# A change to a kernel

A Trainium2 kernel in Tile. Each change is traced through the code before it is run; then its result is given, and at the end why.

## The inputs

From the reference program:

~~~python
D_MODEL = 1024
BATCH = 1
SEQ = 256
DEPTH = 2
GRID_W = 64
CTX_LEN = 256
HEAD_DIM = 64
A_Q_HEADS = 16
A_KV_HEADS = 4
A_GROUP = A_Q_HEADS // A_KV_HEADS
WINDOW = 128
BLOCK = 128
B_HEADS = D_MODEL // (2 * HEAD_DIM)
N_EXPERTS = 16
N_GROUPS = 4
GROUP_SIZE = N_EXPERTS // N_GROUPS
TOP_K = 2
GROUP_SCORE_K = 2
D_EXPERT = D_MODEL // 2
ROPE_THETA = 10000.0
N_A_LAYERS = (DEPTH + 1) // 2
N_B_LAYERS = DEPTH // 2
DEEPNORM_ALPHA = (2 * DEPTH) ** 0.25
DEEPNORM_BETA = (8 * DEPTH) ** -0.25
LN_EPS = 1e-6
SUBLN_EPS = 1e-5
NEG_INF = -1e30
ATTN_SCALE = HEAD_DIM ** -0.5
kernel_name = "hybrid_swa_diffattn_sharedrouter_moe_dit"
F32 = jnp.float32
_drawn_inputs = setup_inputs
def setup_inputs(seed: int = 0) -> dict:
    key = jax.random.key(seed)
    ks = jax.random.split(key, 22)
    def nrm(k, shape, scale):
        return jax.random.normal(k, shape, F32) * scale
    D = D_MODEL
    qa = A_Q_HEADS * HEAD_DIM
    kva = A_KV_HEADS * HEAD_DIM
    dq = B_HEADS * 2 * HEAD_DIM
    return {
        "x": nrm(ks[0], (BATCH, SEQ, D), 1.0),
        "c": nrm(ks[1], (BATCH, D), 1.0),
        "ctx": nrm(ks[2], (BATCH, CTX_LEN, D), 1.0),
        "c_ctx": nrm(ks[3], (D,), 1.0),
        "w_ada": nrm(ks[4], (DEPTH, D, 6 * D), 0.5 * D ** -0.5),
        "b_ada": nrm(ks[5], (DEPTH, 6 * D), 0.02),
        "wqkv_a": nrm(ks[6], (N_A_LAYERS, D, qa + 2 * kva), D ** -0.5),
        "wo_a": nrm(ks[7], (N_A_LAYERS, qa, D), qa ** -0.5 * DEEPNORM_BETA),
        "sink_a": nrm(ks[8], (N_A_LAYERS, A_Q_HEADS), 0.5),
        "wqkv_b": nrm(ks[9], (N_B_LAYERS, D, 3 * dq), D ** -0.5),
        "wo_b": nrm(ks[10], (N_B_LAYERS, dq, D), dq ** -0.5 * DEEPNORM_BETA),
        "lambda_b": nrm(ks[11], (N_B_LAYERS, 4, HEAD_DIM), 0.1),
        "subln_b": 1.0 + nrm(ks[12], (N_B_LAYERS, 2 * HEAD_DIM), 0.02),
        "ln_attn_g": 1.0 + nrm(ks[13], (DEPTH, D), 0.02),
        "ln_attn_b": nrm(ks[14], (DEPTH, D), 0.02),
        "ln_ffn_g": 1.0 + nrm(ks[15], (DEPTH, D), 0.02),
        "ln_ffn_b": nrm(ks[16], (DEPTH, D), 0.02),
        "w_router": nrm(ks[17], (D, N_EXPERTS), D ** -0.5),
        "router_bias": nrm(ks[18], (N_EXPERTS,), 0.01),
        "w_gate": nrm(ks[19], (DEPTH, N_EXPERTS, D, D_EXPERT), D ** -0.5),
        "w_up": nrm(ks[20], (DEPTH, N_EXPERTS, D, D_EXPERT), D ** -0.5),
        "w_down": nrm(ks[21], (DEPTH, N_EXPERTS, D_EXPERT, D), D_EXPERT ** -0.5 * DEEPNORM_BETA),
    }
def setup_inputs(seed=0):
    import zlib
    import numpy as np
    out = dict(_drawn_inputs(seed))
    spreads = {}
    factors = {'b_ada': 3.048,
     'sink_a': 43.319,
     'lambda_b': 5.329,
     'subln_b': 113.424,
     'router_bias': 2.817}
    for name, (base, spread) in spreads.items():
        noise = np.random.default_rng([zlib.crc32(name.encode()), seed]).standard_normal(out[name].shape)
        drawn = base * np.exp(spread * noise) if base else spread * noise
        out[name] = __import__('jax').numpy.asarray(drawn.astype(out[name].dtype))
    for name, factor in factors.items():
        out[name] = (out[name] * factor).astype(out[name].dtype)
    return out
~~~

## The kernel

This version passes the check below. Parts that the changes do not touch are left out, as marked.

~~~python
import math
from contextlib import ExitStack
import concourse.bass as bass
import concourse.tile as tile
from concourse import mybir
from concourse.bass import ds
from concourse._compat import with_exitstack
FT = mybir.dt.float32
FR = mybir.dt.float32r
BF = mybir.dt.bfloat16
I32 = mybir.dt.int32
AF = mybir.ActivationFunctionType
OP = mybir.AluOpType
AX = mybir.AxisListType
D = 1024
NT = 4
ALPHA = 4.0 ** 0.25
LAM_INIT = 0.8 - 0.6 * math.exp(-0.3)
NEG = -1e30
BIG = 4096
SCALE = 0.125
C_ID, C_TRI, C_ONE, C_M0, C_M1 = 0, 128, 256, 384, 512
C_HALF = 642
C_V = 643
C_E512 = 651
C_L = 667
# ... lines 27 to 30 left out
C_COS = 956
C_SIN = 1084
C_LOW = 1212
C_QM2 = 1340
NCON = 1341
NPAR = 561
@with_exitstack
def backbone(ctx: ExitStack, tc: tile.TileContext, xin, cv, consts, params, w_ada, lnrows, wqkv_a, wo_a,
             wqkv_b, wo_b, w_gu, w_dn, out, dbg=None):
    nc = tc.nc
    RING, WMIX, WMOE, DEEP, EARLY = 5, 2, 2, 2, 1
    keep = ctx.enter_context(tc.tile_pool(name="keep", bufs=1))
    ring = ctx.enter_context(tc.tile_pool(name="ring", bufs=RING))
    psum = ctx.enter_context(tc.tile_pool(name="psum", bufs=2, space=bass.MemoryType.PSUM))
    small = ctx.enter_context(tc.tile_pool(name="small", bufs=4))
    BANKS = {"b": 6, "tp": 2}
    def bank(tag="b"):
        return psum.tile([128, 512], FT, tag=tag, name=tag, bufs=BANKS[tag])
    def after(i, first, reason, wait=True):
        kind = mybir.DependencyClass.Sync if wait else mybir.DependencyClass.NoSync
        tc.add_manual_dep(i.ins, first.ins.name, mybir.DependencyInfo(kind, mybir.DependencyReason.DATA), reason=reason)
    def show(name, ap):
        if dbg is not None and name in dbg:
            nc.gpsimd.dma_start(dbg[name], ap)
    stream = []
# ... lines 56 to 59 left out
    ORDER = [list(range(16)), [4 * g + i for i in (3, 2, 1, 0) for g in (3, 2, 1, 0)]]
    def experts(l):
        r = []
        for i, e in enumerate(ORDER[l]):
            r += [("gu", l, e, 0), ("gu", l, e, 1)]
            if i:
                r.append(("dn", l, ORDER[l][i - 1]))
        return r + [("dn", l, ORDER[l][15])]
# ... lines 68 to 73 left out
    ready = {}
    state = {"next": 0, "routed": False, "stop": 999, "behind": None}
    used, loads = {}, []
    pools = [[ring, RING, len(stream), None]]
    lent = {}
    def pump(most=99):
        while state["next"] < min(len(stream), state["stop"]) and most > 0:
            for p in pools:
                if p[1] and state["next"] < p[2]:
                    break
            else:
# ... lines 85 to 91 left out
            t = p[0].tile([128, 4096], FT, tag="w", name="w")[:, :src.shape[1]]
            if key[0] in ("gu", "dn") and key[1] == 1 and state["routed"]:
                e = key[2]
                if e not in used:
# ... lines 96 to 100 left out
            if state["behind"] is not None:
                tc.add_manual_dep(load.ins, state["behind"].ins.name,
                                  mybir.DependencyInfo(mybir.DependencyClass.Sync, mybir.DependencyReason.DATA),
                                  reason="more urgent transfers first")
                state["behind"] = None
            if len(loads) > DEEP:
                tc.add_manual_dep(load.ins, loads[-1 - DEEP].ins.name,
# ... lines 108 to 112 left out
    def weight(*key):
        return ready[key]
    def done(*key):
        del ready[key]
        lent.pop(key)[1] += 1
        pump()
    def widen(name, n, last):
        cm = tc.tile_pool(name=name, bufs=n, side="right")
        pools.append([cm.__enter__(), n, stream.index(last) + 1, cm])
        pump()
    def narrow():
        while len(pools) > 1:
            pools.pop()[3].__exit__(None, None, None)
    con = keep.tile([128, NCON], FT, name="con")
    hpools, opools = [tc.tile_pool(name="hpool0", bufs=1)], [tc.tile_pool(name="opool0", bufs=1)]
    H0, O0 = hpools[0].__enter__(), opools[0].__enter__()
    cvr = O0.tile([16, 128], FT, name="cvr", bufs=1)
    X = keep.tile([128, NT, D], FT, name="X")
    par = keep.tile([128, NPAR], FT, name="par")
# ... lines 132 to 152 left out
    mhalf = keep.tile([128, 1], FT, name="mhalf")
# ... lines 154 to 157 left out
    modc = keep.tile([128, 2, 2, 48], FT, name="modc")
    cst = O0.tile([128, 8, 32], FT, name="cst")
    nc.vector.memset(cst, 0.0)
    sl = O0.tile([16, 128], FT, name="sl", bufs=1)
# ... lines 162 to 167 left out
    lam = keep.tile([128, 8], FT, name="lam")
    lscr = O0.tile([128, 64], FT, name="lscr", bufs=1)
# ... lines 170 to 176 left out
    subg = keep.tile([128, 1], FT, name="subg")
    nc.vector.tensor_scalar(subg, colt[:, 128:129], 1.0 - LAM_INIT, None, op0=OP.mult)
    def ada(P, l, s):
# ... lines 180 to 186 left out
        tmp = P.tile([128, 512], FT, name="adat", bufs=1)
# ... lines 188 to 192 left out
        m = small.tile([128, 2, 4], FT, name="adam")
        nc.vector.tensor_reduce(m, p2.rearrange("p (j c r) -> p r j c", j=4, c=4)[:, 0:2], op=OP.add, axis=AX.X)
        nc.vector.tensor_add(modc[:, l, :, 4 * s:4 * s + 4], m, b[:, None, :].to_broadcast([128, 2, 4]))
    def mod_rows(P, l):
# ... lines 197 to 201 left out
        bt = small.tile([128, 2, 8], FT, name="bt", bufs=1)
# ... lines 203 to 207 left out
        mr = P.tile([96, 128], FT, name="mr", bufs=1)
        nc.vector.tensor_copy(mr, pt[:96, :128])
        nc.gpsimd.dma_start(modD[l], mr)
    def row_bcast(pool, l, v, z, name, eng=nc.gpsimd):
        t = pool.tile([128, D], FT, name=name, bufs=1)
        src = modD[l][48 * z + 8 * v:48 * z + 8 * v + 8, :].rearrange("a b -> (a b)")
        eng.dma_start(t, src[None, :].to_broadcast([128, D]))
        return t
    def mod_bcast(H, l, z):
        return [row_bcast(H, l, v, z, f"h{i}") for i, v in enumerate((2, 4, 3))]
    def first_rows(H, l):
        return mod_bcast(H, l, 0) + [ln_bcast(H, l, 0, "h3")]
    def features(H):
        t = [H.tile([128, D], FT, name=f"h{i}") for i in range(4)]
        return [t[c // 2][:, 512 * (c % 2):512 * (c % 2) + 512] for c in range(8)]
    def ln_bcast(pool, l, i, name, eng=nc.gpsimd):
        t = pool.tile([128, D], FT, name=name, bufs=1)
        eng.dma_start(t, lnrows[l, i:i + 1, :].to_broadcast([128, D]))
        return t
    def transposed(hT, c0, c1):
        for c in range(c0, c1):
            pt = bank("tp")
            for t in range(NT):
                nc.tensor.transpose(pt[:, 128 * t:128 * t + 128], X[:, t, 128 * c:128 * c + 128], ident)
            if c % 2:
                nc.vector.tensor_copy(hT[c], pt)
            else:
                nc.scalar.activation(hT[c], pt, AF.Copy)
    def halves(x, hi, lo):
        return (nc.scalar.activation(hi, x, AF.Copy),
                nc.vector.tensor_tensor(lo, x, hi.bitcast(FT), op=OP.subtract))
    def modulate(pool, H, xT, l, p0, p1, hi, lo):
        sc = small.tile([128, 2, 8], FT, name="sc1", bufs=2)
        nc.vector.tensor_scalar(sc[:, :, 2 * p0:2 * p1], modc[:, l, :, 8 + 2 * p0:8 + 2 * p1], 1.0, None, op0=OP.add)
        for p in range(p0, p1):
            h = pool.tile([128, 2, 512], FT, name="hm", bufs=2)
# ... lines 244 to 249 left out
            hi.append(pool.tile([128, 2, 512], FR, name=f"hi{p}", bufs=1))
            lo.append(H.tile([128, 2, 512], FR, name=f"h{p}", bufs=1))
            for i in range(2):
                halves(h[:, i, :], hi[p][:, i, :], lo[p][:, i, :])
    def project3(pool, ps, hi, lo, w, ts, k0=0, k1=8, between=None):
        steps = []
        for k in range(k0, k1):
            if between:
                between(k)
            wh = pool.tile([128, 512], FR, name="wh", bufs=2)
            wl = pool.tile([128, 512], FR, name="wl", bufs=2)
# ... lines 261 to 264 left out
            for t, p in zip(ts, ps):
                for j, wh, wl in steps:
                    for i, (x, y) in enumerate(((hi, wh), (lo, wh), (hi, wl))):
                        nc.tensor.matmul(p, x[j // 2][:, j % 2, 128 * t:128 * t + 128], y, start=j == 0 and i == 0,
                                         stop=j == 7 and i == 2)
            steps = []
    def rope(pool, ps, dst, t, nh, dup=1):
        cos = con[:, C_COS + 64 * t:C_COS + 64 * t + 64]
        sin = con[:, C_SIN + 64 * t:C_SIN + 64 * t + 64].rearrange("p (r b d) -> p r b d", r=2, b=2)
        t1 = pool.tile([128, 512], FT, name="rt1", bufs=2)
        t2 = pool.tile([128, 512], FT, name="rt2", bufs=1)
# ... lines 276 to 293 left out
    def rstd_of(var, eps, n, both=False):
        r = small.tile([128, n], FT, name="rstd")
        nc.vector.tensor_scalar(r, var, eps, None, op0=OP.add)
        r2 = small.tile([128, n], FT, name="rstd2")
        i = nc.gpsimd.tensor_tensor(r2, r, mhalf.to_broadcast([128, n]), op=OP.pow)
        return (r2, i) if both else r2
    def attention_a(A, H, qT):
        kk = [A.tile([128, 4, 512], FR, name=f"kk{i}", bufs=1) for i in range(2)]
        va = A.tile([128, NT, 256], FT, name="va", bufs=1)
        idr = A.tile([128, 128], FR, name="idr", bufs=1)
        nc.scalar.activation(idr, ident, AF.Copy)
        todo = list(rest)
        def next_ada(n=1):
            for _ in range(n):
                if todo:
                    _, l, s = todo.pop(0)
                    ada(A, l, s)
                    if s == 11:
                        mod_rows(A, l)
        with tc.tile_pool(name="proj", bufs=1) as P:
# ... lines 314 to 331 left out
            def keys(t):
                kd = qT[:, t, :256]
                ks = [P.tile([128, 512], FR, name="ks", bufs=2).rearrange("p (v a d) -> p v a d", v=4, a=2)
# ... lines 335 to 347 left out
            def between(s, k):
                if s == 0 and 0 < k < 5:
                    keys(k - 1)
                if k in (2, 4, 6):
                    next_ada()
# ... lines 353 to 363 left out
        with tc.tile_pool(name="core", bufs=1) as P:
            return heads_a(P, H, qT, kk, va, idr, next_ada, todo)
    def heads_a(P, H, qT, kk, va, idr, next_ada, todo):
        masks = P.tile([128, 3, 128], BF, name="masks", bufs=1)
        nc.vector.tensor_copy(masks[:, 0], ident)
        nc.vector.tensor_copy(masks[:, 1:3], con[:, C_M0:C_M0 + 256].rearrange("p (a b) -> p a b", a=2))
        def queries(c, t):
            qs = P.tile([128, 4, 2, 2, 64], FR, name="qs", bufs=1)
            qq = P.tile([128, 2, 4, 128], FR, name="qq", bufs=2)
# ... lines 373 to 384 left out
        class Unit:
            def __init__(self, n, qq, c, t, i):
                self.c, self.t, self.i, self.kv, self.qq = c, t, i, 2 * c + i, qq
                self.pr = [p[:, j, :] for p in [H.tile([128, 2, 512], FT, name=f"h{2 * (n % 2) + j}") for j in range(2)]
                           for j in range(2)]
                self.k0, self.nk = (0, 512) if t < 2 else (256, 256)
                self.mx = small.tile([128, 4], FT, name="mx")
                self.nm = small.tile([128, 4], FT, name="nm")
                self.dm = small.tile([128, 3, 4], FT, name="dm")
                self.pT = []
            def score(self, g):
                c, t, nk = self.c, self.t, self.nk
                ps = bank()
                for j in range(2):
                    nc.tensor.matmul(ps[:, :nk], self.qq[:, self.i, g],
                                     kk[j][:, self.kv, self.k0:self.k0 + nk], start=j == 0, stop=j == 1 and t > 1)
                if t < 2:
                    m0 = 128 - 128 * t
                    nc.tensor.matmul(ps[:, m0:m0 + 128], masks[:, 0], masks[:, 1 + t], start=False, stop=True)
                nc.vector.tensor_reduce(self.mx[:, g:g + 1], ps[:, :nk], op=OP.max, axis=AX.X)
                nm = self.nm[:, g:g + 1]
# ... lines 406 to 409 left out
            def sums(self):
                dm = self.dm
                nc.vector.tensor_sub(dm[:, 0], self.nm, nsink[:, 4 * self.kv:4 * self.kv + 4])
                nc.scalar.activation(dm[:, 1], dm[:, 0], AF.Exp)
                nc.vector.tensor_add(dm[:, 1], dm[:, 1], dm[:, 2])
                nc.vector.reciprocal(self.rp[:, self.i, :], dm[:, 1])
            def turn(self, kc):
                if kc >= self.nk // 128:
                    return
                pt = bank("tp")
                for g in range(4):
                    nc.tensor.transpose(pt[:, 128 * g:128 * g + 128], self.pr[g][:, 128 * kc:128 * kc + 128], ident)
                pT = P.tile([128, 512], FT, name="pT", bufs=8)
                if kc % 2:
                    nc.vector.tensor_copy(pT, pt)
                else:
                    nc.scalar.activation(pT, pt, AF.Copy)
                self.pT.append(pT)
        def denominators(u):
            rB = P.tile([128, 4, 2, 64], FT, name="rB", bufs=1)
            nc.gpsimd.tensor_copy(rB, u.rp.rearrange("p i g -> p g i")[:, :, :, None].to_broadcast([128, 4, 2, 64]))
            pr = bank("tp")
            for g in range(4):
                nc.tensor.transpose(pr[:, 128 * g:128 * g + 128], rB[:, g].rearrange("p i d -> p (i d)"), ident)
            rT = P.tile([128, 512], FT, name="rT", bufs=2)
            nc.scalar.activation(rT, pr, AF.Copy)
            return rT
        def values(us, rT):
            c, t = us[0].c, us[0].t
            po = bank()
            n = us[0].nk // 128
            for kc in range(n):
                for j in range(2):
                    kv = us[j].kv
                    nc.tensor.matmul(po[64 * j:64 * j + 64, :], va[:, us[0].k0 // 128 + kc, 64 * kv:64 * kv + 64],
                                     us[j].pT[kc], start=kc == 0, stop=kc == n - 1, tile_position=(0, 64 * j))
            nc.vector.tensor_mul(qT[:, 4 * c:4 * c + 4, 128 * t:128 * t + 128], po.rearrange("p (g q) -> p g q", g=4),
                                 rT.rearrange("p (g q) -> p g q", g=4))
# ... lines 448 to 451 left out
        for n, key in enumerate(order + [None]):
            u = Unit(n, qq, *key) if key else None
            if u and u.i == 0:
                rp = small.tile([128, 2, 4], FT, name="rp")
# ... lines 456 to 464 left out
            if u:
                u.sums()
            rT = denominators(prev) if prev and prev.i == 1 else None
            if n % 4 != 3:
                next_ada()
            if rT is not None:
                values((pair, prev), rT)
            if u and u.i == 0:
                ahead = queries(*order[n + 2][:2]) if n + 2 < len(order) else None
            elif u:
# ... lines 475 to 478 left out
    def attention_b(A, H, O, L, hi, lo, oT, ps):
        kT = A.tile([128, 8, 512], FT, name="kT", bufs=1)
        vb = A.tile([128, NT, D], FT, name="vb", bufs=1)
        with tc.tile_pool(name="projb", bufs=1) as P:
            for s in (2, 3, 4, 5, 0, 1):
# ... lines 484 to 488 left out
                for t in ts:
# ... lines 490 to 492 left out
                    q = P.tile([128, 512], FT, name="q", bufs=2)
# ... lines 494 to 504 left out
        with tc.tile_pool(name="coreb", bufs=1) as P:
            late = heads_b(P, O, L, kT, vb, oT)
        return rows, late
    def heads_b(P, O, L, kT, vb, oT):
        G = last_rows(P, 0, nc.sync)
        def update(j, behind):
            x = X[:, j // 4, 512 * (j // 2 % 2):512 * (j // 2 % 2) + 512]
            g = G[:, j % 2, 512 * (j // 2 % 2):512 * (j // 2 % 2) + 512]
            after(nc.gpsimd.tensor_tensor(x, x, g, op=OP.add if j % 2 else OP.mult), behind, "not urgent")
        qzs = [P.tile([128, 2, 128], FT, name=f"qz{i}", bufs=1) for i in range(4)]
        for qz in qzs:
# ... lines 516 to 518 left out
        class Unit:
            def __init__(self, n, t, h):
                self.t, self.h = t, h
                self.qz = qzs[n % 4]
                self.pr = L.tile([128, 2, 512], FT, name=f"lo{n % 4}")
                self.nm = small.tile([128, 2], FT, name="nmb")
                self.mx = small.tile([128, 2], FT, name="mxb")
                self.den = small.tile([128, 2], FT, name="denb")
# ... lines 527 to 529 left out
                if h % 4 == 0:
                    state["dd"] = small.tile([128, 4], FT, name="dd")
                self.dd = state["dd"]
            def score(self, m):
                ps = bank()
                nc.tensor.matmul(ps, self.qz[:, m, :], kT[:, self.h, :], start=True, stop=True)
                nc.vector.tensor_reduce(self.mx[:, m:m + 1], ps, op=OP.max, axis=AX.X)
                nc.vector.tensor_scalar(self.nm[:, m:m + 1], self.mx[:, m:m + 1], -SCALE, None, op0=OP.mult)
                nc.scalar.activation(self.pr[:, m, :], ps, AF.Exp, bias=self.nm[:, m:m + 1], scale=SCALE,
                                     accum_out=self.den[:, m:m + 1])
            def mixed(self):
                den, j = self.den, self.h % 4
                cf = small.tile([128, 2], FT, name="cfb")
                nc.vector.reciprocal(cf[:, 0:1], den[:, 1:2])
                nc.vector.reciprocal(self.dd[:, j:j + 1], den[:, 0:1])
                nc.vector.scalar_tensor_tensor(cf[:, 1:2], den[:, 0:1], cf[:, 0:1], nlam, op0=OP.mult, op1=OP.mult)
                return nc.vector.scalar_tensor_tensor(self.pr[:, 0, :], self.pr[:, 1, :], cf[:, 1:2], self.pr[:, 0, :],
                                                      op0=OP.mult, op1=OP.add)
            def turn(self):
                pt = bank("tp")
                for kc in range(4):
                    nc.tensor.transpose(pt[:, 128 * kc:128 * kc + 128], self.pr[:, 0, 128 * kc:128 * kc + 128], ident)
                self.aT = P.tile([128, 512], FT, name="aT", bufs=3)
                nc.scalar.activation(self.aT, pt, AF.Copy)
            def value(self):
                j = self.h % 4
                if j == 0:
                    state["po"] = bank()
                po = state["po"]
                for kc in range(4):
                    nc.tensor.matmul(po[:, 128 * j:128 * j + 128], self.aT[:, 128 * kc:128 * kc + 128],
                                     vb[:, kc, 128 * self.h:128 * self.h + 128], start=kc == 0, stop=kc == 3)
                return normed_heads(self, po) if j == 3 else None
        def normed_heads(u, po):
            t, s = u.t, u.h // 4
            od = O.tile([128, 4, 128], FT, name="od", bufs=2)
            nc.vector.tensor_tensor(od, po.rearrange("p (h d) -> p h d", h=4),
                                    u.dd[:, :, None].to_broadcast([128, 4, 128]), op=OP.mult)
            sq = P.tile([128, 128], FT, name="sq", bufs=1)
            ss = small.tile([128, 4], FT, name="ss")
            for j in range(4):
                nc.scalar.activation(sq, od[:, j, :], AF.Square, accum_out=ss[:, j:j + 1])
            ms = small.tile([128, 4], FT, name="ms")
            nc.vector.tensor_scalar(ms, ss, 1.0 / 128, None, op0=OP.mult)
            r = rstd_of(ms, 1e-5, 4)
            nc.gpsimd.tensor_mul(od, od, r[:, :, None].to_broadcast([128, 4, 128]))
            def rest():
                pt = bank("tp")
                for j in range(4):
                    nc.tensor.transpose(pt[:, 128 * j:128 * j + 128], od[:, j, :], ident)
                nc.scalar.activation(oT[:, 4 * s:4 * s + 4, 128 * t:128 * t + 128],
                                     pt.rearrange("p (j k) -> p j k", j=4), AF.Copy, scale=subg)
            return rest
        keys = [(t, h) for t in range(2) for h in range(8)]
        us, later = [], []
        for n in range(len(keys) + 3):
            if n < len(keys):
                us.append(Unit(n, *keys[n]))
                us[n].score(0)
            if 0 <= n - 2 < len(keys):
                us[n - 2].turn()
            if n < len(keys):
                us[n].score(1)
                i = us[n].mixed()
                if n > 3 and n < 12:
                    update(n - 4, i)
            if later and later[0][0] <= n:
                later.pop(0)[1]()
            if 0 <= n - 3 < len(keys):
                r = us[n - 3].value()
                if r:
                    later.append((n + 2, r))
        return [r for _, r in later]
    gates = [keep.tile([128, 2, NT], FT, name="gates")] * 2
    ixx = [keep.tile([128, 128], I32, name="ixx")] * 2
    ixy = [keep.tile([128, 128], I32, name="ixy")] * 2
    ixz = [keep.tile([128, 128], I32, name="ixz")] * 2
    nch = [keep.tile([128, 16], I32, name="nch")] * 2
    def mix_out(P, H, l, oT, name, nt, rows, late=()):
        w = [weight(name, n).rearrange("p (k n) -> p k n", k=8) for n in range(2)]
        g = rows[3]
        b = ln_bcast(P, l, 1, "lnb")
        R = Router(P, l, nt)
        stats = {}
        def attended(t):
            z = t // 2
            if t == 2:
                rows[:3] = mod_bcast(H, l, 1)
            st = small.tile([128, 2, 6], FT, name="bst")
            for n in range(2):
                ps = bank()
                for k in range(8):
                    nc.tensor.matmul(ps, oT[:, k, 128 * t:128 * t + 128], w[n][:, k, :], start=k == 0, stop=k == 7)
                    if k == 1:
                        R.flush()
                if t == 0 and n == 0:
                    for r in late:
                        r()
                if n:
                    if t == 0:
                        R.sums()
                    R.turn(t, 0)
                    if t:
                        R.choose(t - 1)
                elif t:
                    R.turn(t - 1, 1)
                    normalise(t - 1)
                tm = P.tile([128, 512], FT, name="tm", bufs=2)
                u = X[:, t, 512 * n:512 * n + 512]
                nc.vector.tensor_tensor(tm, ps, rows[0][:, 512 * n:512 * n + 512], op=OP.mult)
                i = nc.vector.scalar_tensor_tensor(u, u, ALPHA, tm, op0=OP.mult, op1=OP.add)
                nc.vector.bn_stats(st[:, n, :], u)
            if t and t < nt - 1:
                R.place(t - 1, i)
            if t == nt - 1:
                done(name, 0)
                done(name, 1)
            mv = small.tile([128, 2], FT, name="bmv")
            nc.vector.bn_aggr(mv, st.rearrange("p a b -> p (a b)"))
            r = rstd_of(mv[:, 1:2], 1e-6, 1)
            nm = small.tile([128, 1], FT, name="nmr")
            nc.vector.scalar_tensor_tensor(nm, mv[:, 0:1], -1.0, r, op0=OP.mult, op1=OP.mult)
            stats[t] = r, nm, rows[1], rows[2]
            return R.scaled(t, r, nm)
        def normalise(t):
            r, nm, a2, b2 = stats.pop(t)
            x = X[:, t, :]
            h2 = P.tile([128, D], FT, name="h2", bufs=2)
            dst = x2D[l][256 * t:256 * t + 256, :].rearrange("(p s) d -> p s d", s=2)
            if t < nt - 1:
                nc.scalar.activation(x, x, AF.Identity, scale=r, bias=nm)
            def rows2(eng, q, behind=None):
                i = eng.tensor_mul(h2[:, q], x[:, q], a2[:, q])
                if behind:
                    after(i, behind, "less urgent", False)
                eng.tensor_add(h2[:, q], h2[:, q], b2[:, q])
            if t < nt - 1:
                rows2(nc.vector, slice(0, 512))
                rows2(nc.gpsimd, slice(512, 1024))
                nc.scalar.dma_start(dst, h2.rearrange("p (s d) -> p s d", s=2))
                nc.gpsimd.tensor_mul(x, x, g)
                nc.gpsimd.tensor_add(x, x, b)
                return
            for n in range(2):
                q = slice(512 * n, 512 * n + 512)
                nc.scalar.activation(x[:, q], x[:, q], AF.Identity, scale=r, bias=nm)
            R.choose(t)
            rows2(nc.gpsimd, slice(0, 512))
            nc.scalar.dma_start(dst[:, 0], h2[:, :512])
            rows2(nc.gpsimd, slice(512, 768))
            rows2(nc.vector, slice(768, 1024), R.chose)
            nc.scalar.dma_start(dst[:, 1], h2[:, 512:])
        def last(t):
            x = X[:, t, :]
            after(nc.vector.tensor_mul(x, x, g), R.end, "less urgent", False)
            nc.vector.tensor_add(x, x, b)
        for t in range(nt):
            i = attended(t)
        R.turn(nt - 1, 1)
        R.flush()
        R.place(nt - 2, i)
        normalise(nt - 1)
        R.place(nt - 1)
        R.finish()
        last(nt - 1)
    class Router:
        def __init__(self, P, l, nt):
            self.P, self.l, self.nt = P, l, nt
            self.sel = P.tile([128, nt, 16], FT, name="r_sel", bufs=1)
            self.s = P.tile([128, nt, 16], FT, name="r_s", bufs=1)
            self.lists = bank()
            self.w = P.tile([128, nt // 2, 8, 32], FT, name="r_w", bufs=1)
            self.c = P.tile([128, nt // 2, 32], FT, name="r_c", bufs=1)
            self.off = {}
            self.pend = []
            self.turned = None
            for z in range(nt // 2):
                for i, c0 in enumerate((32, 24)):
                    nc.vector.tensor_mul(self.w[:, z, :, 16 * i:16 * i + 16], wr,
                                         modc[:, l, z, c0:c0 + 8, None].to_broadcast([128, 8, 16]))
            self.wk = P.tile([128, nt // 2, 32], FT, name="r_wk", bufs=1)
            nc.vector.tensor_reduce(self.wk, self.w.rearrange("p z k e -> p z e k"), op=OP.add, axis=AX.X)
        def sums(self):
            nz = self.nt // 2
            pc = bank()
            nc.tensor.matmul(pc[:, :32 * nz], ones, self.wk.rearrange("p z e -> p (z e)"), start=True, stop=True)
            nc.vector.tensor_copy(self.c, pc[:, :32 * nz].rearrange("p (z e) -> p z e", z=nz))
        def sm(self, shape, name, dt=FT, bufs=1):
            return self.P.tile([128] + shape, dt, name="r_" + name, bufs=bufs)
        def ranks(self, v, n, name):
            vj = v[:, :, None, :].to_broadcast([128, n, 4, 4])
            vi = v[:, :, :, None].to_broadcast([128, n, 4, 4])
            L = con[:, C_L:C_L + 16].rearrange("p (i j) -> p i j", i=4)
            c = self.sm([n, 4, 2, 4], name + "cp")
            nc.vector.tensor_tensor(c[:, :, :, 1], vj, vi, op=OP.is_equal)
            nc.vector.tensor_tensor(c[:, :, :, 0], vj, vi, op=OP.is_gt)
            nc.vector.tensor_tensor(c[:, :, :, 1], c[:, :, :, 1], L[:, None].to_broadcast([128, n, 4, 4]), op=OP.mult)
            r = self.sm([n, 4], name + "rk")
            nc.vector.tensor_reduce(r, c.rearrange("p n i a j -> p n i (a j)"), op=OP.add, axis=AX.X)
            return r
        def turn(self, t, n):
            z = t // 2
            hr = self.P.tile([128, 4, 128], FT, name="hr", bufs=2)
            pt = bank("tp")
            for j in range(4):
                self.turned = nc.tensor.transpose(pt[:, 128 * j:128 * j + 128],
                                                  X[:, t, 512 * n + 128 * j:512 * n + 128 * j + 128], ident)
            nc.scalar.activation(hr, pt.rearrange("p (j k) -> p j k", j=4), AF.Copy)
            def logits():
                if n == 0:
                    self.pl = bank()
                pl = self.pl
                for j in range(4):
                    self.logit = nc.tensor.matmul(pl[:, :16], hr[:, j, :], self.w[:, z, 4 * n + j, 0:16],
                                                  start=n == 0 and j == 0, stop=n == 1 and j == 3)
                if n:
                    r, o = self.off.pop(t)
                    nc.vector.scalar_tensor_tensor(self.s[:, t], pl[:, :16], r, o, op0=OP.mult, op1=OP.add)
                    nc.scalar.activation(self.s[:, t], self.s[:, t], AF.Sigmoid)
            self.pend.append(logits)
        def flush(self):
            while self.pend:
                self.pend.pop(0)()
        def scaled(self, t, r, nm):
            z = t // 2
            o = self.sm([16], "off", bufs=2)
            i = nc.vector.scalar_tensor_tensor(o, self.c[:, z, 0:16], nm, self.c[:, z, 16:32], op0=OP.mult, op1=OP.add)
            self.off[t] = r, o
            return i
        def choose(self, t):
            sm = self.sm
            s = self.s[:, t, :]
            bi = sm([16], "b")
            nc.vector.tensor_add(bi, s, rb)
            bg = bi.rearrange("p (g i) -> p g i", i=4)
            rk = self.ranks(bg, 4, "e")
            bm = sm([4, 4], "bm")
            nc.vector.scalar_tensor_tensor(bm, rk, 1.5, bg, op0=OP.is_lt, op1=OP.mult)
            gs = sm([1, 4], "gs")
            nc.vector.tensor_reduce(gs[:, 0], bm, op=OP.add, axis=AX.X)
            gr = self.ranks(gs, 1, "g")
            gsel = sm([4], "gsel")
            nc.vector.tensor_scalar(gsel, gr[:, 0], 0.5, None, op0=OP.is_lt)
            gb = gsel[:, :, None].to_broadcast([128, 4, 4])
            sel = self.sel
            nc.vector.scalar_tensor_tensor(sel[:, t].rearrange("p (g i) -> p g i", i=4), rk, 1.5, gb,
                                           op0=OP.is_lt, op1=OP.mult)
            selk = sm([2, 16], "selk")
            for k in range(2):
                self.chose = nc.vector.scalar_tensor_tensor(selk[:, k].rearrange("p (g i) -> p g i", i=4), rk, float(k), gb,
                                               op0=OP.is_equal, op1=OP.mult)
            self.chosen = selk
        def place(self, t, behind=None):
            sm, sel, selk = self.sm, self.sel, self.chosen
            pos = bank()
            i = nc.tensor.matmul(pos[:, :16], ident, con[:, C_E512:C_E512 + 16], start=True, stop=False)
            after(i, self.logit if t == self.nt - 1 else self.turned, "more urgent", False)
            for u in range(t):
                nc.tensor.matmul(pos[:, :16], ones, sel[:, u, :], start=False, stop=False)
            nc.tensor.matmul(pos[:, :16], tri, sel[:, t, :], start=False, stop=True)
            aw = sm([2, 16], "aw")
            i = nc.vector.tensor_mul(aw, selk, pos[:, None, :16].to_broadcast([128, 2, 16]))
            if behind:
                after(i, behind, "less urgent", False)
            ai = sm([2], "ai", I32)
            with nc.allow_low_precision("whole numbers below 8192"):
                nc.vector.tensor_reduce(ai, aw, op=OP.add, axis=AX.X)
            rc = sm([2, 2], "rc", I32)
            nc.vector.tensor_scalar(rc[:, 0], ai, 6, None, op0=OP.arith_shift_right)
            nc.vector.tensor_scalar(rc[:, 1], ai, 63, None, op0=OP.bitwise_and)
            rcf = sm([2, 2], "rcf")
            nc.vector.tensor_copy(rcf, rc)
            for k in range(2):
                oh = sm([2, 128], "oh", bufs=2)
                nc.vector.tensor_scalar(oh[:, 0], con[:, C_I64:C_I64 + 128], rcf[:, 1, k:k + 1], None, op0=OP.is_equal)
                v = C_V + 2 * t + k
                self.lastop = nc.vector.tensor_scalar(oh[:, 1], con[:, C_I128:C_I128 + 128], rcf[:, 0, k:k + 1],
                                                      con[:, v:v + 1], op0=OP.is_equal, op1=OP.mult)
                i = nc.tensor.matmul(self.lists[:, :128], oh[:, 0], oh[:, 1], start=t == 0 and k == 0,
                                     stop=t == self.nt - 1 and k == 1)
                after(i, self.logit, "more urgent", False)
            if t < self.nt - 1:
                self.weights(t, selk)
            self.last = t, selk
        def weights(self, t, selk):
            sm = self.sm
            sw = sm([2, 16], "sw")
            after(nc.vector.tensor_mul(sw, selk, self.s[:, None, t, :].to_broadcast([128, 2, 16])), self.lastop,
                  "more urgent", False)
            sk = sm([2], "sk")
            nc.vector.tensor_reduce(sk, sw, op=OP.add, axis=AX.X)
            den = sm([1], "den")
            nc.vector.tensor_add(den, sk[:, 0:1], sk[:, 1:2])
            nc.vector.reciprocal(den, den)
            nc.vector.tensor_scalar(gates[self.l][:, :, t], sk, den, None, op0=OP.mult)
        def finish(self):
            l, nt = self.l, self.nt
            pl = self.lists[:, :128]
            nc.vector.tensor_scalar(ixy[l], pl, con[:, C_HM1:C_HM1 + 1], None, op0=OP.add)
            ix = nc.vector.tensor_scalar(ixx[l], ixy[l], 0xffff - 1024, None, op0=OP.bitwise_and)
            pcount = bank()
            for t in range(nt):
                i = nc.tensor.matmul(pcount[:, :16], ones, self.sel[:, t, :], start=t == 0, stop=t == nt - 1)
                after(i, self.logit, "more urgent", False)
            cnt = self.sm([16], "cnt")
            after(nc.vector.tensor_copy(cnt, pcount[:, :16]), self.lastop, "more urgent", False)
            cc = self.sm([16, 16], "cc", bufs=1)
            nc.vector.tensor_tensor(cc, cnt[:, :, None].to_broadcast([128, 16, 16]),
                                    con[:, None, C_C32:C_C32 + 16].to_broadcast([128, 16, 16]), op=OP.is_gt)
            with nc.allow_low_precision("whole numbers up to 16"):
                after(nc.vector.tensor_reduce(nch[l], cc, op=OP.add, axis=AX.X), ix, "more urgent", False)
            pls = self.sm([128], "pls", bufs=1)
            nc.vector.tensor_copy(pls, pl)
            pz = bank()
            nc.tensor.matmul(pz[:, :128], con[:, C_LOW:C_LOW + 128], pls, start=True, stop=True)
            self.end = nc.vector.tensor_scalar(ixz[l], pz[:, :128], 2.0, con[:, C_QM2:C_QM2 + 1], op0=OP.mult, op1=OP.add)
            self.weights(*self.last)
    def moe(P, H, l):
        ntok = 512 // (l + 1)
        N0, N1, AHEAD0, AHEAD1 = 4, 3, 3, 2
        order = ORDER[l]
        bufs = [None] * 8
        for i in range(4):
            b = H.tile([128, D], FT, name=f"h{i}")
            bufs[i], bufs[4 + i] = b[:, :512], b[:, 512:]
        scat = []
        def gather(dst, ix):
            nc.gpsimd.indirect_dma_start(
                out=dst, out_offset=None, in_=x2D[l], in_offset=bass.IndirectOffsetOnAxis(ap=ix, axis=0),
                bounds_check=2 * ntok - 1, oob_is_err=False)
        def load_x(xg, xT):
            px = bank("tp")
            for kk in range(4):
                nc.tensor.transpose(px[:, 128 * kk:128 * kk + 128], xg[:, 128 * kk:128 * kk + 128], ident)
            nc.vector.tensor_copy(xT, px.rearrange("p (k s) -> p k s", k=4))
        def act(ph, sg, n):
            nc.scalar.activation(sg[:, :n], ph[:, 0:n], AF.Silu)
            nc.vector.tensor_mul(sg[:, :n], ph[:, n:2 * n], sg[:, :n])
        def gate_up(ph, xT, wg, sg, between=None):
            for hf in range(2):
                w = wg[hf].rearrange("p (k f n) -> p k f n", k=4, f=2)
                for kk in range(4):
                    for f in range(2):
                        nc.tensor.matmul(ph[64 * f:64 * f + 64, :], xT[:, kk, 64 * hf:64 * hf + 64], w[:, kk, f, :],
                                         start=hf == 0 and kk == 0, stop=hf == 1 and kk == 3, tile_position=(0, 64 * f))
                if between and hf == 0:
                    between()
            act(ph, sg, 256)
        def turn(hh, hT, n=2):
            pt = bank("tp")
            for j in range(n):
                nc.tensor.transpose(pt[:, 128 * j:128 * j + 128], hh[:, 128 * j:128 * j + 128], ident)
            nc.vector.tensor_copy(hT[:, :128 * n], pt[:, :128 * n])
        def scatter(y, dst, ix, inside=False):
            i = nc.gpsimd.indirect_dma_start(
                out=dst, out_offset=bass.IndirectOffsetOnAxis(ap=ix, axis=0), in_=y, in_offset=None,
                bounds_check=dst.shape[0] - 1, oob_is_err=False)
            if not inside:
                for j in scat:
                    tc.declare_no_dep(i.ins, j.ins, reason="every row has one writer")
                scat.append(i)
        def down(py, hT, wd, ix, y, inside=False):
            w = wd.rearrange("p (j d) -> p j d", j=4)
            for f in range(2):
                for j in range(2):
                    for dh in range(2):
                        nc.tensor.matmul(py[64 * dh:64 * dh + 64, :], hT[:, 128 * j + 64 * f:128 * j + 64 * f + 64],
                                         w[:, 2 * f + j, 512 * dh:512 * dh + 512], start=f == 0 and j == 0,
                                         stop=f == 1 and j == 1, tile_position=(0, 64 * dh))
            nc.vector.tensor_copy(y, py)
            scatter(y, yD[l], ix, inside)
        def gate_up32(ph, xT, wg, sg, between=None):
            for hf in range(2):
                w = wg[hf].rearrange("p (k f g b n) -> p k f b g n", k=4, f=2, g=2, b=2)
                for kk in range(4):
                    for f in range(4):
                        nc.tensor.matmul(ph[32 * f:32 * f + 32, :256].rearrange("p (g n) -> p g n", g=2),
                                         xT[:, kk, 64 * hf:64 * hf + 32], w[:, kk, f // 2, f % 2],
                                         start=hf == 0 and kk == 0, stop=hf == 1 and kk == 3, tile_position=(0, 32 * f))
                if between and hf == 0:
                    between()
            act(ph, sg, 128)
        def down32(py, hT, wd, ix, y):
            w = wd.rearrange("p (j d) -> p j d", j=4)
            for f in range(4):
                for q in range(4):
                    nc.tensor.matmul(py[32 * q:32 * q + 32, :256], hT[:, 32 * f:32 * f + 32],
                                     w[:, f, 256 * q:256 * q + 256], start=f == 0, stop=f == 3, tile_position=(0, 32 * q))
            nc.vector.tensor_copy(y[:, :256], py[:, :256])
            scatter(y[:, :256], yD[l].rearrange("r (h d) -> (r h) d", h=2), ix)
        def col(ix, e, c):
            return ix[:, 8 * e + c:8 * e + c + 1]
        def fetch(i, c):
            if i < 16:
                gather(bufs[N0 + i % N1 if c else i % N0], col(ixx[l], order[i], c))
# ... lines 925 to 929 left out
        xT0 = [P.tile([128, 4, 128], FT, name="xT", bufs=2)]
        load_x(bufs[0], xT0[0])
        x1 = P.tile([128, 4, 128], FT, name="x1", bufs=1)
        hT0 = P.tile([128, 256], FT, name="hT0", bufs=1)
        hT1 = P.tile([128, 256], FT, name="hT1", bufs=1)
        sg0 = P.tile([128, 256], FT, name="sg0", bufs=1)
        y1 = P.tile([128, 512], FT, name="y1", bufs=1)
        b2 = [bufs[7], P.tile([128, 512], FT, name="xg8", bufs=1)]
# ... lines 938 to 940 left out
        def first(i):
# ... lines 942 to 944 left out
            if i < 15:
                xT0[0] = P.tile([128, 4, 128], FT, name="xT", bufs=2)
            sg1[i] = P.tile([128, 256], FT, name="sg1", bufs=2)
            p0, p1 = bank(), bank()
            def last():
                if i:
                    turn(sg0, hT0)
            def ahead():
                if i < 15:
                    load_x(bufs[(i + 1) % N0], xT0[0])
            def far():
# ... lines 956 to 959 left out
                with tc.If(n[i] > 5) as five:
# ... lines 961 to 963 left out
                    with tc.If(n[i] > 6):
                        with tc.For_i(3, (n[i] + 1) // 2, 1) as c:
                            ic = P.tile([128, 2], I32, name="ic", bufs=1)
# ... lines 967 to 977 left out
            def both():
                last()
                load_x(bufs[N0 + i % N1], x1)
# ... lines 981 to 1007 left out
        def second(i):
            e = order[i]
            wd = weight("dn", l, e)
            y0 = P.tile([128, 512], FT, name="y", bufs=2)
# ... lines 1012 to 1031 left out
        def count(i):
            n[i] = nc.values_load(nch[l][0:1, order[i]:order[i] + 1], min_val=0, max_val=16)
# ... lines 1034 to 1051 left out
    def gain2(mr, G, z, behind=None):
        first = None
        for h in range(2):
            pg = bank()
            for j in range(4):
# ... lines 1057 to 1059 left out
                if behind:
                    after(i, behind, "less urgent")
                first = first or i
            nc.scalar.activation(G[:, z, 512 * h:512 * h + 512], pg, AF.Copy)
        return first
    def last_rows(pool, l, eng):
        G = pool.tile([128, 2, D], FT, name="rows2", bufs=1)
        for i in range(2):
            eng.dma_start(G[:, i], lnrows[l, 2 + i:3 + i, :].to_broadcast([128, D]))
        return G
    class Combine:
        def __init__(self, P, l, nt):
            self.P, self.l, self.pows = P, l, {}
            mr = P.tile([96, 128], FT, name="mr", bufs=1)
            nc.sync.dma_start(mr, modD[l])
            self.G = P.tile([128, nt // 2, D], FT, name="G2", bufs=1)
            self.first = gain2(mr, self.G, 0)
            self.dg = P.tile([128, nt, 2, 128], FT, name="dg", bufs=1)
            for t in range(nt):
                for k in range(2):
                    i = nc.gpsimd.tensor_mul(self.dg[:, t, k], ident, gates[l][:, k, t:t + 1].to_broadcast([128, 128]))
                    after(i, self.first, "after the experts")
            if nt > 2:
                gain2(mr, self.G, 1, i)
            self.Y = []
            for t in range(nt):
                Y = P.tile([128, 2, D], FT, name="Y", bufs=min(nt, 3))
# ... lines 1087 to 1089 left out
        def tile(self, t):
            Y, g2 = self.Y[t], self.G[:, t // 2]
            st = small.tile([128, 2, 6], FT, name="bst")
            for q in range(2):
                c = slice(512 * q, 512 * q + 512)
                ps = bank()
                for k in range(2):
                    nc.tensor.matmul(ps, self.dg[:, t, k], Y[:, k, c], start=k == 0, stop=k == 1)
                tm = self.P.tile([128, 512], FT, name="tm", bufs=2)
                nc.vector.tensor_mul(tm, ps, g2[:, c])
                u = X[:, t, c]
                nc.vector.scalar_tensor_tensor(u, u, ALPHA, tm, op0=OP.mult, op1=OP.add)
                nc.vector.bn_stats(st[:, q, :], u)
            mv = small.tile([128, 2], FT, name="bmv")
            nc.vector.bn_aggr(mv, st.rearrange("p a b -> p (a b)"))
            r, p = rstd_of(mv[:, 1:2], 1e-6, 1, True)
            self.pows[t] = p
            nm = small.tile([128, 1], FT, name="nmr")
            nc.vector.scalar_tensor_tensor(nm, mv[:, 0:1], -1.0, r, op0=OP.mult, op1=OP.mult)
            x = X[:, t, :]
            nc.scalar.activation(x, x, AF.Identity, scale=r, bias=nm)
    def combine(P, hi, lo):
        cm = P.tile([128, 2, 2, 8], FT, name="cm", bufs=1)
        sc = P.tile([128, 2, 8], FT, name="sc", bufs=1)
# ... lines 1114 to 1118 left out
        W = [ring.tile([128, 8, 512], FR, tag="w", name="wfr") for _ in range(2)]
        pools[0][1] -= 2
        w = weight("qkvb", 2).rearrange("p (k n) -> p k n", k=8)
        C = Combine(P, 0, NT)
        state["stop"], state["behind"] = 999, C.last
        for k in range(8):
            i = halves(w[:, k, :], W[0][:, k], W[1][:, k])[0]
            after(i, C.first, "after the experts")
        done("qkvb", 2)
        def pair(z, p0=0, p1=4):
            for p in range(p0, p1):
# ... lines 1130 to 1135 left out
                hm = P.tile([128, 2, 256], FT, name="hm", bufs=2)
# ... lines 1137 to 1149 left out
        def product(z, k0=0, k1=8):
            if k0 == 0:
                ps.extend([bank() for _ in range(2)])
            for k in range(k0, k1):
                for t in range(2):
                    q = slice(256 * z + 128 * t, 256 * z + 128 * t + 128)
                    for i, (x, y) in enumerate(((hi, W[0]), (lo, W[0]), (hi, W[1]))):
                        nc.tensor.matmul(ps[2 * z + t], x[k // 2][:, k % 2, q], y[:, k], start=k == 0 and i == 0,
                                         stop=k == 7 and i == 2)
        C.tile(0)
        C.tile(1)
        pair(0)
        C.tile(2)
        C.tile(3)
# ... lines 1164 to 1173 left out
    def final(P):
        C = Combine(P, 1, 2)
        G = last_rows(P, 1, nc.sync)
        C.tile(0)
        C.tile(1)
        for t in range(2):
            for q in range(2):
                c = slice(512 * q, 512 * q + 512)
                x = X[:, t, c]
                eng = nc.gpsimd if t == 0 and q else nc.vector
                i = eng.tensor_mul(x, x, G[:, 0, c])
                if eng is nc.gpsimd:
                    after(i, C.pows[1], "more urgent")
                eng.tensor_add(x, x, G[:, 1, c])
                (nc.scalar if q else nc.sync).dma_start(out[128 * t:128 * t + 128, c], x)
    H = H0
    oT = O0.tile([128, 8, 512], FT, name="oT")
    with tc.tile_pool(name="atta", bufs=1) as P:
# ... lines 1192 to 1194 left out
    with tc.tile_pool(name="mixa", bufs=1) as P:
# ... lines 1196 to 1203 left out
    with tc.tile_pool(name="moe0", bufs=1) as P:
        moe(P, H, 0)
    narrow()
    with tc.tile_pool(name="opool1", bufs=1) as O:
        with tc.tile_pool(name="lpool1", bufs=1) as L:
            hi = [H.tile([128, 2, 512], FR, name=f"h{p}") for p in range(4)]
            lo = [L.tile([128, 2, 512], FR, name=f"lo{p}") for p in range(4)]
            with tc.tile_pool(name="comb0", bufs=1) as P:
                ps = combine(P, hi, lo)
            show("x2", X)
            oT = O.tile([128, 8, 256], FT, name="oT1")
            with tc.tile_pool(name="attb", bufs=1, reuse_waits="tile") as P:
                rows, late = attention_b(P, H, O, L, hi, lo, oT, ps)
        widen("wide2", WMIX, ("dn", 1, ORDER[1][15]))
        with tc.tile_pool(name="mixb", bufs=1) as P:
# ... lines 1219 to 1222 left out
    with tc.tile_pool(name="moe1", bufs=1) as P:
        moe(P, H, 1)
    narrow()
    with tc.tile_pool(name="comb1", bufs=1) as P:
# ... lines 1227 to 1262 left out
    def slices(w):
        k, n = w.shape
        return w.reshape(k // 128, 128, n // 512, 512).transpose(2, 1, 0, 3).reshape(n // 512, 128, 4096)
    def rows(v):
        return np.broadcast_to(v.reshape(1, -1), (128, v.size))
# ... lines 1268 to 1288 left out
def kernel(**inputs):
    import numpy as np
    import concourse.bacc as bacc
    from concourse.bass_utils import run_bass_kernel_spmd
    arrays = _layout(**{n: np.asarray(v) for n, v in inputs.items()})
    nc = bacc.Bacc("TRN2", target_bir_lowering=False, num_devices=1)
    args = [nc.dram_tensor("in_" + n, a.shape, mybir.dt.from_np(a.dtype), kind="ExternalInput").ap() for n, a in arrays.items()]
    out = nc.dram_tensor("out", (256, 1024), FT, kind="ExternalOutput").ap()
    with tile.TileContext(nc) as tc:
        backbone(tc, *args, out)
    r = run_bass_kernel_spmd(nc, [{"in_" + n: a for n, a in arrays.items()}], core_ids=[0])
    return r.results[0]["out"].reshape(1, 256, 1024)
~~~

## The check

Each version is built for the chip and then run in the instruction-level simulator with its race detector on. The run must end, and the outputs must be finite and agree with the reference within bounds. A version can fail by a data race, a semaphore race, a deadlock, NaN or inf, wrong values, a read of memory that it has not written, or a refusal by the build. The simulator fills memory that was never written with NaN and refuses most reads of bytes that still belong to an earlier tile. Tile gives a tile its slot at its first write; tiles of one tag take their slots in the order in which the code first writes them, while other ready work may be reordered; a deadlock over slots is found when the kernel is built.

## Change 1, to the kernel above

~~~diff
--- before.py
+++ after.py
@@ -622,6 +622,10 @@
                     nc.tensor.matmul(ps, oT[:, k, 128 * t:128 * t + 128], w[n][:, k, :], start=k == 0, stop=k == 7)
                     if k == 1:
                         R.flush()
+                        if n and t:
+                            R.choose(t - 1)
+                    if n and t and k == 6:
+                        R.place(t - 1)
                 if t == 0 and n == 0:
                     for r in late:
                         r()
@@ -629,8 +633,6 @@
                     if t == 0:
                         R.sums()
                     R.turn(t, 0)
-                    if t:
-                        R.choose(t - 1)
                 elif t:
                     R.turn(t - 1, 1)
                     normalise(t - 1)
@@ -639,8 +641,6 @@
                 nc.vector.tensor_tensor(tm, ps, rows[0][:, 512 * n:512 * n + 512], op=OP.mult)
                 i = nc.vector.scalar_tensor_tensor(u, u, ALPHA, tm, op0=OP.mult, op1=OP.add)
                 nc.vector.bn_stats(st[:, n, :], u)
-            if t and t < nt - 1:
-                R.place(t - 1, i)
             if t == nt - 1:
                 done(name, 0)
                 done(name, 1)
@@ -687,7 +687,6 @@
             i = attended(t)
         R.turn(nt - 1, 1)
         R.flush()
-        R.place(nt - 2, i)
         normalise(nt - 1)
         R.place(nt - 1)
         R.finish()
@@ -807,7 +806,6 @@
                                                       con[:, v:v + 1], op0=OP.is_equal, op1=OP.mult)
                 i = nc.tensor.matmul(self.lists[:, :128], oh[:, 0], oh[:, 1], start=t == 0 and k == 0,
                                      stop=t == self.nt - 1 and k == 1)
-                after(i, self.logit, "more urgent", False)
             if t < self.nt - 1:
                 self.weights(t, selk)
             self.last = t, selk
@@ -830,7 +828,6 @@
             pcount = bank()
             for t in range(nt):
                 i = nc.tensor.matmul(pcount[:, :16], ones, self.sel[:, t, :], start=t == 0, stop=t == nt - 1)
-                after(i, self.logit, "more urgent", False)
             cnt = self.sm([16], "cnt")
             after(nc.vector.tensor_copy(cnt, pcount[:, :16]), self.lastop, "more urgent", False)
             cc = self.sm([16, 16], "cc", bufs=1)
~~~

### Trace

1. The hunks, in order.
- Hunk 1 (`attended`, k loop): `R.choose(t - 1)` now follows `R.flush()` at k == 1 of n == 1. `R.place(t - 1)` is issued at k == 6 of n == 1, inside the open accumulation into `ps`. It touches tag "b" (`pos`, `lists`) and the `r_*` tiles.
- Hunk 2: `choose` is removed from after `R.turn(t, 0)`.
- Hunk 3: `R.place(t - 1, i)` is removed from the end of `attended`, with its `behind` edge.
- Hunk 4: `R.place(nt - 2, i)` is removed from the tail.
- Hunks 5 and 6: the NoSync edges to `self.logit` go from the `lists` and `pcount` matmuls.

2. Is each tile still placed exactly once? With nt = 4: t=0 does neither call; t=1 gives choose(0), place(0); t=2 gives choose(1), place(1); t=3 gives choose(2), place(2). The tail runs `normalise(3)`, whose `R.choose(t)` is choose(3), and then `R.place(nt - 1)`. With nt = 2: t=1 gives place(0), and the tail gives place(1). The set is 0..nt-1 in ascending order, so `start=t == 0 and k == 0` and `stop=t == self.nt - 1 and k == 1` still bracket the `lists` group.

3. Does choose(t-1) read `self.s[:, t-1]` after it is written? Trip t=1: at n=0, k=1 the flush runs logits(0,0), which creates `self.pl`. After that loop `R.turn(t - 1, 1)` appends logits(0,1). At n=1, k=1 the flush pops it: four matmuls with `stop=n == 1 and j == 3`, then the `scalar_tensor_tensor` into `self.s[:, t]` and the Sigmoid. `self.off.pop(t)` finds key 0, set by `R.scaled` at the end of `attended(0)`. choose(0) comes on the next line, so the read follows the write; Tile makes the ACT-to-DVE wait. For t=3 the keys are 2, and the same chain holds.

4. Is `self.chosen` the right tile in place? place(t-1) reads it five matmuls after choose(t-1), with no choose between. "selk" has one buffer; its readers `aw` and, through `self.weights(t, selk)`, `sw` are written before choose(t). For the last tile `self.last = t, selk` keeps choose(3)'s tile, which nothing replaces. Closed by those call positions.

5. Do attributes exist at first use? `self.turned` is set by `R.turn(0, 0)` at t=0 and again by turn(0,1). In place(0) the edge to `self.turned` therefore points at an earlier instruction; formerly, with nt = 4, it pointed at turn(1,0), also earlier. `self.logit` is still read in `place` for t == nt-1, after the tail's flush. `lastop` is set in `place` before `weights`. Inside `place`, `k` is a local, so the outer loop variable survives.

6. Can matmuls inside the open `ps` group spoil its sum? `first_mm` clears bits of the bank that its output is in, as the Trainium skill's PSUM page says. `pos` and `lists` come from `bank()`, each `[128, 512]` FT, one whole 2 KiB bank; `ps` has another. Live at k=6 of t=1: `ps`, `pos`, `lists`, and perhaps `pl(0)` or an undrained earlier `ps`. At most five of six "b" banks.

7. Could slots or queues form a cycle? Suppose TensorE keeps code order: k=6, `pos`, `lists`, k=7. `pos` with `tri` needs `sel[:, 0]` from DVE; `lists` needs `oh` from DVE, which needs `pos`. The DVE work needs logits(0,1) and Sigmoid, issued on TensorE at k=1. The DVE reader of `ps`, `tm`, is written after all of place, so it is not ahead of the chain. First writes of tag "b": ps(1,1), pos(0), lists, then ps(2,0). The slots of ps(1,1) and `lists` stay held past these writes, but at most five of six "b" banks are live. The wait costs time on TensorE and does not close a loop.

8. What waits go with the removed edges? All are `after(..., False)`, class NoSync, giving priority only. `pcount` reads `self.sel[:, t, :]`, an ordinary tracked read of choose's output; `lists` reads `oh`. The `behind` edges on `aw` were also NoSync, and `aw` reads `selk` and `pos`. No data ordering is lost.

9. Single-buffered scratch (`aw`, `ai`, `rc`, `rcf`, `sw`): place(t-1) is rewritten a whole token tile later, with readers already written. `gates` column t-1 is written by `weights` with `self.s[:, t-1]` done. `normalise(t-1)` now precedes choose(t-1) as before, and `rows2(..., R.chose)` for the last tile still follows `R.choose(t)`. The new calls add no operand kinds and no tiles, so space does not change.

10. Weighing: no fault was followed to a failure. The riskiest access is the `lists` write in the middle of the `ps` accumulation, closed by `self.lists = bank()` holding its own bank. The remaining doubt is scheduling over the six slots. Forecast: the version should pass, with possible change only in timing.

Verdict before the run: it passes the check (chance of passing: 88 in 100).

### Result

The version passed the check.

## Why change 1 passed

A near version read memory that it had not written, or went out of bounds:

~~~text
RuntimeError: Attempt to read data for sbuf tensor r_s_2486 (id: 375) accessed memory that's potentially conflicting with
  - kk0_134 (line 301, id: 28)
~~~

From that version to this one:

~~~diff
--- before.py
+++ after.py
@@ -619,11 +619,11 @@
             for n in range(2):
                 ps = bank()
-                if n and t:
-                    R.choose(t - 1)
                 for k in range(8):
                     nc.tensor.matmul(ps, oT[:, k, 128 * t:128 * t + 128], w[n][:, k, :], start=k == 0, stop=k == 7)
                     if k == 1:
                         R.flush()
-                    if n and t and k == 7:
+                        if n and t:
+                            R.choose(t - 1)
+                    if n and t and k == 6:
                         R.place(t - 1)
                 if t == 0 and n == 0:
~~~

The riskiest move is `R.choose(t - 1)`. Its first read is `nc.vector.tensor_add(bi, s, rb)` on `self.s[:, t - 1]`, which is written only inside the deferred `logits`. For t = 1, `R.turn(t - 1, 1)` at n = 0 appends logits(0, 1). The next `R.flush()` comes at k == 1 of n = 1, and runs the `scalar_tensor_tensor` and Sigmoid into `self.s[:, 0]`. `choose` stands on the lines after that flush, so Tile sees a write and then a read, and orders them.

The near version called `R.choose(t - 1)` before `for k in range(8)`, ahead of the flush. At t = 1 nothing had written `r_s`, so its bytes still belonged to an earlier tile, and the read met `kk0_134`. The message names `r_s_2486` but not the instruction; the other reads of that tile, the Sigmoid's and the one for `sw` in `weights`, come after its write in the code, which leaves `choose`'s `tensor_add`. The other difference, k == 7 to k == 6 for `place`, moves a read of `r_s` in `weights`, but both positions stand after the flush.

That a slot comes at the first write, and that most reads of bytes still belonging to an earlier tile are refused, is from the check's text; the message agrees. In the kernel before, `choose` followed `R.turn(t, 0)`, after the whole k loop and its flush.

On a chip. No chip run of this version is shown, and a pass in the simulator leaves that open.

The trace in hindsight. The forecast was right. Step 3 decided it: it walked the flush, the `off.pop`, the Sigmoid and then `choose`.

These three statements are false, none bearing on the outcome. Step 7: "logits(0,1) and Sigmoid, issued on TensorE"; the Sigmoid is `nc.scalar.activation`. Step 8: "giving priority only"; a NoSync edge records an enforced order without a semaphore wait. Step 9: "a whole token tile later"; between place(2) at k == 6 of t = 3 and place(3) lie only the rest of `attended(3)`, `turn`, `flush` and `normalise(3)`.

The pass settles the slot-cycle doubt of step 7 for this build.

To carry over. When a call is moved relative to a queue of deferred closures such as `pend`, find the flush that runs the closure writing the data it reads, and check that this flush stands before the moved read on the first trip.
